# A change to a kernel

A Trainium2 kernel in raw Bass. Each change is traced through the code before it is run; then its result is given, and at the end why.

## The inputs

From the reference program:

~~~python
D_MODEL = 1024
BATCH = 1
SEQ = 256
DEPTH = 2
DEC_BATCH = 1
DEC_SEQ = 64
PAST_LEN = 256
CHUNK = 64
MLA_HEADS = 8
Q_RANK = 256
KV_RANK = 256
NOPE_DIM = 64
ROPE_DIM = 32
V_DIM = 64
ROPE_THETA = 10000.0
Q_BLOCK = 128
ATTN_SCALE = (NOPE_DIM + ROPE_DIM) ** -0.5
MLSTM_HEADS = 4
MLSTM_DH = 128
MLSTM_WIDTH = MLSTM_HEADS * MLSTM_DH
GMLP_GROUPS = 4
GMLP_DG = 128
GMLP_WIDTH = GMLP_GROUPS * GMLP_DG
GMLP_CHUNK = 128
BRANCH_WIDTH = 512
N_BRANCH = 3
N_EXPERTS = 16
N_GROUPS = 4
EXPERTS_PER_GROUP = N_EXPERTS // N_GROUPS
TOP_K = 2
D_EXPERT = 256
D_SHARED = 256
DN_ALPHA = (2 * DEPTH) ** 0.25
DN_BETA = (8 * DEPTH) ** -0.25
EPS = 1e-5
IN_SIZES = (Q_RANK, KV_RANK, ROPE_DIM, MLSTM_WIDTH, MLSTM_WIDTH, MLSTM_WIDTH,
            MLSTM_HEADS, MLSTM_HEADS, MLSTM_WIDTH, GMLP_WIDTH, GMLP_WIDTH, N_BRANCH * D_MODEL)
D_IN = sum(IN_SIZES)
FGATE_OFF = sum(IN_SIZES[:7])
kernel_name = 'streaming_hybrid_mla_mlstm_gmlp_moe'
~~~

The reference program's inputs, by name, type and shape:

~~~text
x_prompt: float32 [1, 256, 1024]
x_sample: float32 [1, 64, 1024]
cache_mla_ckv: float32 [2, 1, 256, 256]
cache_mla_krope: float32 [2, 1, 256, 32]
state_mlstm_c: float32 [2, 1, 4, 128, 128]
state_mlstm_n: float32 [2, 1, 4, 128]
state_mlstm_m: float32 [2, 1, 4]
w_in: float32 [2, 1024, 6696]
b_in: float32 [2, 6696]
q_norm_g: float32 [2, 256]
kv_norm_g: float32 [2, 256]
w_uq: float32 [2, 256, 768]
w_ukv: float32 [2, 256, 1024]
gmlp_ln_g: float32 [2, 512]
gmlp_ln_b: float32 [2, 512]
gmlp_ws: float32 [2, 4, 128, 128]
gmlp_bs: float32 [2, 4, 128]
w_branch: float32 [2, 3, 512, 1024]
w_out: float32 [2, 1024, 1024]
ln1_g: float32 [2, 1024]
ln1_b: float32 [2, 1024]
router_w: float32 [1024, 16]
router_b: float32 [16]
moe_w_gate: float32 [2, 16, 1024, 256]
moe_w_up: float32 [2, 16, 1024, 256]
moe_w_down: float32 [2, 16, 256, 1024]
shared_w_gate: float32 [2, 1024, 256]
shared_w_up: float32 [2, 1024, 256]
shared_w_down: float32 [2, 256, 1024]
ln2_g: float32 [2, 1024]
ln2_b: float32 [2, 1024]
~~~

## The kernel

This version passes the check below. Parts that the changes do not touch are left out, as marked.

~~~python
from contextlib import ExitStack
import concourse.bass as bass
import numpy as np
from concourse import mybir
F32, F16 = mybir.dt.float32, mybir.dt.float16
ALU = mybir.AluOpType
ACT = mybir.ActivationFunctionType
AXX = mybir.AxisListType.X
P = 128
DM, L = 1024, 2
TP, TS, PAST = 256, 64, 256
T = TP + TS
KD = DM // P
HEADS, NOPE, ROPE, VD, RANK = 8, 64, 32, 64, 256
MH, DH, CH, MC = 4, 128, 64, 128
GW = 512
EXPERTS, GROUPS, PER_GROUP, DE = 16, 4, 4, 256
ALPHA = (2 * L) ** 0.25
EPS = 1e-5
ATT_SCALE = (NOPE + ROPE) ** -0.5
KSCALE = DH ** -0.5
NEG = -1e30
MROW = NOPE + ROPE
KATT = MROW + 2
KEYS = PAST + T
KH = KEYS // 2
WS = 64.0
XS = 4.0
UN = 1.0 / (WS * XS)
# ... lines 30 to 35 left out
CAP = 112
# ... lines 37 to 39 left out
RAW = 8
BLK = 8 * P
FRONT = 9
M0, MPER = FRONT, 8
A0, NATT = M0 + MH * MPER, 16
# ... lines 45 to 58 left out
    def __init__(self, ctx, nc, name, per, before=0):
        self.sem, self.per, self.before = ctx.enter_context(nc.semaphore(name)), per, before
    def value(self, layer, n):
        return layer * self.per + (n + self.before)
def build_trunk(nc, d):
    with ExitStack() as ctx:
        def sb(name, shape, dt=F32):
            return ctx.enter_context(nc.sbuf_tensor(name, shape, dt))
        def sig(name, per, before=0):
            return Signal(ctx, nc, name, per, before)
        w32 = sb("w32", [P, RAW, BLK])
        whi = sb("whi", [P, SLOTS, BLK], F16)
        wlo = sb("wlo", [P, SLOTS, BLK], F16)
        xT = sb("xT", [P, KD * T])
# ... lines 73 to 75 left out
        acc = sb("acc", [P, KD * T])
# ... lines 77 to 99 left out
        gvt = arena_b[:, 12 * T:12 * T + 3 * GW].rearrange("p (i n) -> p i n", i=3)
# ... lines 101 to 108 left out
        rows = sb("rows", [P, 4 * GW])
        ws_t = sb("ws_t", [P, 4 * P])
        c_init = sb("c_init", [P, MH * (DH + 1)])
        m_init = sb("m_init", [MH, L])
        rw = sb("rw", [P, KD, EXPERTS])
        rw_hi = sb("rw_hi", [P, KD, EXPERTS], F16)
        rw_lo = sb("rw_lo", [P, KD, EXPERTS], F16)
        rb = sb("rb", [P, 3, EXPERTS])
        cosT = sb("cosT", [P, T])
        sinT = sb("sinT", [P, T])
        ident = sb("ident", [P, P])
# ... lines 120 to 122 left out
        mmask = sb("mmask", [P, T])
        scan_keep = sb("scan_keep", [MH, T])
        bs_bc = sb("bs_bc", [P, 4 * P])
        mats16 = sb("mats16", [P, 3, P], F16)
        slot_no = sb("slot_no", [P, CAP])
        exp_sel = sb("exp_sel", [P, EXPERTS * P], F16)
        rank4 = sb("rank4", [P, 3, GROUPS])
        rank16 = sb("rank16", [P, 3, EXPERTS])
        acc3 = acc[:, :].rearrange("p (n t) -> p n t", t=T)
# ... lines 132 to 140 left out
        kr_t = front3[0:ROPE, 18:20, :]
        kr = sb("kr", [MROW, KEYS])[NOPE:MROW, :]
# ... lines 143 to 148 left out
        r_x = front3[0:MH, 12:16, :]
# ... lines 150 to 161 left out
        cache = c_st[:, :, :].rearrange("p c n -> p (c n)")[:, 0:2 * PAST]
# ... lines 163 to 168 left out
        k_att = [a[:, 0:4 * KEYS].rearrange("p (n t) -> p n t", t=KEYS) for a in (acc, arena_c)]
# ... lines 170 to 185 left out
        gt_hi = sb("gt_hi", [P, 3, EXPERTS], F16)
        gt_lo = sb("gt_lo", [P, 3, EXPERTS], F16)
        gm16 = sb("gm16", [P, 3, GROUPS], F16)
        place = sb("place", [P, 3, GROUPS])
        most = sb("most", [P, 1])
        most_i = sb("most_i", [P, 1], mybir.dt.int32)
        ht, h1, h2 = mq, mk, mo
# ... lines 193 to 198 stand in the diff
        stored = sig("stored", 16 * 4, 1)
        c_stored = sig("c_stored", 32 * MH, 1)
        consts_set = sig("consts_set", 0)
        ws_masked = sig("ws_masked", 1)
        layer_in = sig("layer_in", 16 * 5)
        rows_fr = sig("rows_fr", 16)
        hi_done = sig("hi_done", NB)
# ... lines 206 to 224 left out
        r_arg = sig("r_arg", 1)
        r_exp = sig("r_exp", 1)
        cols_ps = sig("cols_ps", 1)
        cols_sb = sig("cols_sb", 1)
        rows_out = sig("rows_out", 16)
# ... lines 230 to 271 left out
        m_lo = sig("m_lo", KD)
        acc_pre = sig("acc_pre", 2)
# ... lines 274 to 283 left out
        ln_t = sig("ln_t", 2 * KD)
        rw_h = sig("rw_h", 1)
# ... lines 286 to 308 left out
        e_prod = sig("e_prod", EXPERTS, 2)
        e_hi = sig("e_hi", EXPERTS)
        e_lo = sig("e_lo", EXPERTS)
        sums = sig("sums", 8)
        gb_ps = sig("gb_ps", EXPERTS)
        u_tanh = sig("u_tanh", 2 * (EXPERTS + 1))
        u_free = sig("u_free", 2 * (EXPERTS + 1))
# ... lines 316 to 322 stand in the diff
            return bank[4 + c if c < 3 else (O0 + c) % 4]
        def gate_index(a):
            return a - 2 if a < 4 else a - 4
        def item_bank(i):
            return bank[(A0 + i) % 4]
        def item_done(l, hf, n):
            if n == 3:
# ... lines 330 to 348 left out
        def _(sp):
            H = KD // 2 * T
            def load(n):
                sp.dma_start(w32[:, n % RAW, :], d["w"][n * P:(n + 1) * P, :]
                             ).then_inc(loaded[n % RAW].sem, 16)
            load(0)
            sp.dma_start(xT[:, 0:H], d["x"][:, 0:H]).then_inc(x_in.sem, 16)
            sp.dma_start(xT[:, H:KD * T], d["x"][:, H:KD * T]).then_inc(x_in2.sem, 16)
# ... lines 357 to 372 stand in the diff
                             kv_out[:, :, :].rearrange("p k t -> p (k t)")).then_inc(stored.sem, 16)
                sp.wait_ge(kr_done.sem, kr_done.value(l, 1))
                sp.dma_start(d["kr_out"][bass.ds(l * ROPE, ROPE), :], kr[:, PAST:KEYS]
                             ).then_inc(stored.sem, 16)
                sp.wait_ge(r_arg.sem, r_arg.value(l, 1))
                sp.dma_start(d["m_out"][bass.ds(l * MH, MH), :], m_at[:, :]).then_inc(stored.sem, 16)
            def key_rows(l):
                sp.wait_ge(c_lo.sem, c_lo.value(l, 3))
                sp.dma_start(k_att[0][NOPE:MROW, :, :], kr.unsqueeze(1).broadcast_to([ROPE, 4, KEYS])
                             ).then_inc(rows_0.sem, 16)
                sp.dma_start(k_att[0][MROW:KATT, :, :],
                             d["att_mask"][:, T:T + KEYS].unsqueeze(1).broadcast_to([2, 4, KEYS])
                             ).then_inc(rows_0.sem, 16)
            def query_rows(l):
                sp.wait_ge(num_ps.sem, num_ps.value(l, MH))
                sp.dma_start(q_att[MROW:KATT, :, :, :].rearrange("p h n t -> p (h n) t"),
                             d["att_mask"][:, 0:T].unsqueeze(1).broadcast_to([2, 8, T])
                             ).then_inc(rows_0.sem, 16)
            def key_rows_1(l):
                sp.wait_ge(sp_ps.sem, sp_ps.value(l, MH))
                sp.wait_ge(g_done.sem, g_done.value(l, MH))
                sp.dma_start(k_att[1][NOPE:MROW, :, :], kr.unsqueeze(1).broadcast_to([ROPE, 4, KEYS])
                             ).then_inc(rows_1.sem, 16)
                sp.dma_start(k_att[1][MROW:KATT, :, :],
                             d["att_mask"][:, T:T + KEYS].unsqueeze(1).broadcast_to([2, 4, KEYS])
                             ).then_inc(rows_1.sem, 16)
            def layer_load(l):
                sp.wait_ge(vg_done.sem, vg_done.value(l - 1, MH))
                sp.dma_start(rows[:, :], d["rows"][bass.ds(l, 1), :].broadcast_to([P, 4 * GW])
                             ).then_inc(rows_fr.sem, 16)
                sp.wait_ge(sp_ps.sem, sp_ps.value(l - 1, MH))
                sp.dma_start(ws_t[:, :], d["ws_t"][bass.ds(l * P, P), :]).then_inc(layer_in.sem, 16)
                sp.wait_ge(g_done.sem, g_done.value(l - 1, MH))
                sp.dma_start(bs_bc[:, :], d["bs_row"][bass.ds(l, 1), :].broadcast_to([P, 4 * P])
                             ).then_inc(layer_in.sem, 16)
                sp.wait_ge(st_done.sem, st_done.value(l - 1, MH))
                sp.dma_start(c_init[:, :], d["c_init"][bass.ds(l * P, P), :]).then_inc(layer_in.sem, 16)
                sp.wait_ge(rows_1.sem, rows_1.value(l - 1, 16 * 2))
                sp.dma_start(kr[:, 0:PAST], d["krope"][bass.ds(l * ROPE, ROPE), :]
                             ).then_inc(layer_in.sem, 16)
                sp.wait_ge(num_ps.sem, num_ps.value(l - 1, MH))
                sp.wait_ge(c_stored.sem, c_stored.value(l - 1, 32 * MH))
                sp.dma_start(cache, d["cache"][bass.ds(l * P, P), :]).then_inc(layer_in.sem, 16)
            for n in range(SLOTS, L * NB):
# ... lines 417 to 422 stand in the diff
                    front_out(n // NB)
                if n % NB == M0 + RAW + 9:
                    key_rows(n // NB)
                if n % NB == A0 + RAW + 1:
                    query_rows(n // NB)
                if n % NB == A0 + RAW + 2:
                    key_rows_1(n // NB)
            for c in range(2, KD + 1, 2):
                sp.wait_ge(x_hi.sem, x_hi.value(L, c - KD))
                sp.dma_start(d["y"][:, (c - 2) * T:c * T], xT[:, (c - 2) * T:c * T]
                             ).then_inc(stored.sem, 16)
            sp.wait_ge(stored.sem, stored.value(L, 16 * 4))
            sp.wait_ge(c_stored.sem, c_stored.value(L, 0))
        @block.gpsimd
        def _(pool):
# ... lines 438 to 443 left out
            for first in (num_ps, att_done, dc_ps, h_done, g_done, s_ps, sp_ps, o_lo, t_lo, stored, c_stored,
# ... lines 445 to 448 left out
        def _(act):
            A = nc.scalar.activation
            def hi_at(l, n):
                n += l * NB
                if n < L * NB:
                    act.wait_ge(loaded[n % RAW].sem, 16 * (n // RAW + 1))
                    if n >= SLOTS:
                        act.wait_ge(blk_done.sem, n + 1 - SLOTS)
                    A(whi[:, n % SLOTS, :], w32[:, n % RAW, :], ACT.Copy, scale=WS
                      ).then_inc(hi_done.sem, 1)
            def ln_scalar(l, k, bias, between=None):
# ... lines 460 to 466 left out
                A(ln_r[:, :], var[:, 1, :], ACT.Exp, scale=-0.5).then_inc(ln_std.sem, 1)
                for c in range(KD):
                    act.wait_ge(ln_t.sem, ln_t.value(l, KD * k + c + 1))
                    if l == L - 1 and k == 1:
                        A(xT[:, c * T:(c + 1) * T], xT[:, c * T:(c + 1) * T], ACT.Identity,
                          bias=par_c[:, bias + c:bias + c + 1]).then_inc(x_hi.sem, 1)
                    else:
                        A(xhi[:, c, :], xT[:, c * T:(c + 1) * T], ACT.Identity,
                          bias=par_x[:, bias + c:bias + c + 1]).then_inc(x_hi.sem, 1)
            def square(l, k, c):
# ... lines 477 to 479 left out
                A(ysq[:, c % 4, :], acc[:, c * T:(c + 1) * T], ACT.Square).then_inc(y_sq.sem, 1)
            hi_at(0, 0)
            act.wait_ge(x_in.sem, 16)
            for c in range(KD):
                if c == KD // 2:
                    act.wait_ge(x_in2.sem, 16)
                A(xhi[:, c, :], xT[:, c * T:(c + 1) * T], ACT.Copy, scale=XS).then_inc(x_hi.sem, 1)
            for n in range(1, LEAD + 1):
                hi_at(0, n)
            act.wait_ge(consts_set.sem, N_SET)
            act.wait_ge(par_in.sem, 16)
            for l in range(0, L):
                def hi_lead(g):
# ... lines 493 to 507 stand in the diff
                    act.wait_ge(prev_set.sem, prev_set.value(l - 1, 1))
                A(par_c[:, :], layer_par, ACT.Copy)
                A(par_h[:, :], layer_par, ACT.Copy, scale=0.5)
                A(par_a[:, :], layer_par, ACT.Copy, scale=ALPHA)
                A(par_x[:, :], layer_par, ACT.Copy, scale=XS).then_inc(pars.sem, 1)
                act.wait_ge(pars.sem, pars.value(l, 1))
                for g in range(5):
# ... lines 515 to 521 left out
                    if g == 1:
                        act.wait_ge(f_abs.sem, f_abs.value(l, 1))
                        A(r_f[:, 2, :], r_f[:, 1, :], ACT.Exp, scale=-1.0)
                        act.drain()
                        A(r_f[:, 3, :], r_f[:, 2, :], ACT.Ln, bias=1.0).then_inc(f_ln.sem, 1)
                    if g == 3:
                        act.wait_ge(z_ev.sem, z_ev.value(l, 3))
                        A(ysq[:, 0:2, :], zf[:, 1:3, :], ACT.Square).then_inc(sq_c.sem, 1)
                    if g == 4:
# ... lines 531 to 536 stand in the diff
                        for k in range(2):
                            act.wait_ge(rms_ps.sem, rms_ps.value(l, k + 1))
                            A(rstd[:, k, :], bank[4 + k][:, 0:T], ACT.Ln, scale=DM / RANK,
                              bias=eps_col[:, 0:1])
                        act.drain()
# ... lines 542 to 553 stand in the diff
                                      ).then_inc(rows_in.sem, 16)
                    for n in ((), (0, 1), (2,), (3,))[i]:
                        act.wait_ge(tokv.sem, tokv.value(l, n + 1))
                        A(gvt[:, 0:2, n * P:(n + 1) * P], gvt[:, 0:2, n * P:(n + 1) * P],
                          ACT.Gelu_apprx_tanh)
                        A(gvt[0:TS, 2, n * P:(n + 1) * P], gvt[0:TS, 2, n * P:(n + 1) * P],
                          ACT.Gelu_apprx_tanh).then_inc(gv_act.sem, 1)
                act.wait_ge(gv_var.sem, gv_var.value(l, 1))
                A(stat[:, :, 2:3], stat[:, :, 1:2], ACT.Sqrt, bias=eps_col[:, 0:1]).then_inc(gv_std.sem, 1)
                def latents_hi():
                        act.wait_ge(layer_in.sem, layer_in.value(l, 80))
                        A(kv_hi[:, :, 0:PAST], cache.rearrange("p (k t) -> p k t", k=2), ACT.Copy,
# ... lines 566 to 570 left out
                        A(kv_hi[:, 0, PAST:KEYS], znorm[:, 2, :], ACT.Copy,
                          scale=par_x[:, C_KVG:C_KVG + 1])
                        A(kv_hi[:, 1, PAST:KEYS], znorm[:, 3, :], ACT.Copy,
                          scale=par_x[:, C_KVG + 1:C_KVG + 2]).then_inc(c_hi.sem, 1)
                def latents_out():
                        act.wait_ge(stored.sem, stored.value(l, 0))
# ... lines 577 to 580 left out
                for h in range(0, MH):
                    g0 = h * MPER + M0
                    def evac(step, dst, func, par_t, col, scale=UN):
                        act.wait_ge(blk_done.sem, blk_done.value(l, g0 + (step + 1)))
                        A(dst, bank[(M0 + step) % 4][:, 0:T], func, scale=scale,
# ... lines 586 to 597 left out
                    for i, (t0, n) in enumerate(TILES):
                        a = A(dec_w[0:n, i, 0:n], mrow_m[0:n, bass.ds(h * T + t0, n)], ACT.Exp,
# ... lines 600 to 631 left out
                act.dma_start(d["gv_out"][bass.ds(l * TS, TS), :], gvt[0:TS, 2, :]).then_inc(stored.sem, 16)
# ... lines 633 to 650 left out
                def v_out_hi(hf):
                    if hf:
                        act.wait_ge(stored.sem, stored.value(l, 16 * 4))
# ... lines 654 to 668 left out
                def exps(u):
# ... lines 670 to 673 left out
                    if u % 3 < 2:
                        A(prob[:, 0:P], b[:, 0:P], ACT.Exp, scale=ATT_SCALE,
                          bias=sm[:, 2:3], accum_out=sm[:, 4:5])
                        A(prob[:, P:3 * P], b[:, P:3 * P], ACT.Exp, scale=ATT_SCALE,
                          bias=sm[:, 3:4], accum_out=sm[:, 5:6]).then_inc(p_exp.sem, 1)
                    else:
                        A(prob[:, 0:T], b[:, 0:T], ACT.Exp, scale=ATT_SCALE,
# ... lines 681 to 737 left out
                gate_tanh(15)
                out_hi(3)
                for k in range(0, 3):
                    for j in range(4):
                        hi_at(l, k * 4 + (B0 + j + LEAD))
                for c in range(KD):
                    act.wait_ge(m_used.sem, m_used.value(l, 17 + c))
# ... lines 745 to 760 stand in the diff
                act.preload_act_table_set(LN_EXP)
                square(l, 0, KD - 1)
                ln_scalar(l, 0, C_L1B, lambda: hi_lead(U0))
                act.preload_act_table_set(EXP_TANH)
                UPB = [(U0 + j) % 4 for j in range(4)]
                UE = 2 * (EXPERTS + 1)
                def x_tokens(j):
# ... lines 768 to 772 left out
                for i, b in enumerate((4, 5, 7)):
                    a = A(rt[:, 0, i, :], bank[b][:, i * EXPERTS:(i + 1) * EXPERTS], ACT.Exp, scale=-UN)
# ... lines 775 to 787 left out
                def acc_start(c):
                    a = A(acc[:, c * T:(c + 1) * T], xT[:, c * T:(c + 1) * T], ACT.Identity,
                          scale=ALPHA / XS, bias=par_a[:, C_L1B + c:C_L1B + c + 1])
                    if c == KD - 1:
                        a.then_inc(acc_pre.sem, 1)
# ... lines 793 to 921 left out
        def _(dve):
            V = nc.vector
            def lo_at(l, n):
                n += l * NB
                if n < L * NB:
                    dve.wait_ge(hi_done.sem, n + 1)
                    V.scalar_tensor_tensor(wlo[:, n % SLOTS, :], w32[:, n % RAW, :], WS,
                                           whi[:, n % SLOTS, :], ALU.mult, ALU.subtract
                                           ).then_inc(lo_done.sem, 1)
            def ln_vector(l, k, gain, bias, between=None):
                last = l == L - 1 and k == 1
                par_g = par_c if last else par_x
                def centred(c):
                    V.tensor_tensor(acc[:, c * T:(c + 1) * T], acc[:, c * T:(c + 1) * T],
                                    bank[MEAN_BANK][:, 0:T], ALU.subtract)
                def scaled(c):
                    V.scalar_tensor_tensor(xT[:, c * T:(c + 1) * T], acc[:, c * T:(c + 1) * T],
                                           par_g[:, gain + c:gain + c + 1], ln_r[:, :], ALU.mult, ALU.mult
                                           ).then_inc(ln_t.sem, 1)
                def split(c):
                    dve.wait_ge(x_hi.sem, x_hi.value(l, KD * k + c + 1))
                    V.scalar_tensor_tensor(xlo[:, c, :], xT[:, c * T:(c + 1) * T],
# ... lines 944 to 965 stand in the diff
            def residual(l, k, c, b):
                V.scalar_tensor_tensor(acc[:, c * T:(c + 1) * T], b[:, 0:T], UN,
                                       acc[:, c * T:(c + 1) * T], ALU.mult, ALU.add
                                       ).then_inc(y_done.sem, 1)
                late = k == 1 and c > 3
                if late and c > 4 or not late and c:
                    n = c - 1 if late else c
                    if n <= SUMMED[k]:
                        dve.drain()
                        a = V.tensor_tensor(var[:, 0, :], acc[:, 0:T] if n == 1 else var[:, 0, :],
# ... lines 976 to 982 stand in the diff
                if k == 1 and c in (2, 3):
                    add_square(l, k, c - 1)
                if k == 1 and c == 3:
                    add_square(l, k, c)
                if k == 1 and c == KD - 2:
                    add_square(l, k, 4)
                if k == 1 and c == KD - 1:
                    add_square(l, k, 5)
                    add_square(l, k, 6)
            def add_square(l, k, c):
                dve.wait_ge(y_sq.sem, y_sq.value(l, KD * k + c + 1))
                dve.drain()
                V.tensor_tensor(var[:, 1, :], ysq[:, 0, :] if c == 1 else var[:, 1, :], ysq[:, c % 4, :],
                                ALU.add).then_inc(sq_sum.sem, 1)
            lo_at(0, 0)
            for c in range(KD):
                dve.wait_ge(x_hi.sem, c + 1)
                V.scalar_tensor_tensor(xlo[:, c, :], xT[:, c * T:(c + 1) * T], XS, xhi[:, c, :],
# ... lines 1001 to 1004 left out
            for l in range(0, L):
# ... lines 1006 to 1016 left out
                dve.wait_ge(consts_in.sem, 16 * N_CONST)
                dve.wait_ge(stored.sem, stored.value(l, 0))
                V.tensor_scalar(scan_drop, scan_keep[:, :], -1.0, -NEG, ALU.add, ALU.mult)
                V.tensor_copy(m_at[:, 5:6], m_init[:, bass.ds(l, 1)])
# ... lines 1021 to 1024 left out
                V.tensor_tensor_scan(r_b, scan_keep[:, :], r_f[:, 0, :], 0.0, ALU.mult, ALU.add)
# ... lines 1026 to 1037 left out
                m_p = m_at[:, 0:2].unsqueeze(2).broadcast_to([MH, 2, MC])
# ... lines 1039 to 1042 left out
                V.tensor_scalar(r_x[:, 0, :], r_m, -1.0, None, ALU.mult)
                dve.drain()
                def chunks(ap):
                    return ap.rearrange("p (c t) -> p c t", t=MC)
                V.tensor_tensor(chunks(r_x[:, 1, 0:TP]), chunks(r_x[:, 0, 0:TP]), m_p, ALU.add)
                V.tensor_scalar(r_x[:, 1, TP:T], r_x[:, 0, TP:T], m_at[:, 5:6], None, ALU.add)
                V.tensor_tensor(r_x[:, 2, :], r_x[:, 0, :], r_b, ALU.subtract)
                V.tensor_tensor(chunks(r_x[:, 3, 0:TP]), chunks(r_a[:, 0:TP]),
                                chunks(r_x[:, 0, 0:TP])[:, :, MC - 1:MC].broadcast_to([MH, 2, MC]), ALU.add)
# ... lines 1052 to 1057 stand in the diff
                dve.drain()
                V.tensor_tensor(kr[:, PAST:KEYS], kr_t[:, 0, :], kr_t[:, 1, :], ALU.add
                                ).then_inc(kr_done.sem, 1)
                def tok_out(b, dst2, dst1, row, last):
                    V.scalar_tensor_tensor(dst2, bank[b][:, 0:2 * P].rearrange("p (i n) -> p i n", i=2),
                                           UN, row.unsqueeze(1).broadcast_to([P, 2, P]), ALU.mult,
                                           ALU.add)
                    V.scalar_tensor_tensor(dst1, bank[b][TS:P, 2 * P:3 * P], UN, row[TS:P, :],
# ... lines 1066 to 1069 left out
                dve.wait_ge(rows_fr.sem, rows_fr.value(l, 16))
                for i in range(4):
                    if i < 3:
                        lo_lead(6 + i)
                    if i == 1:
                        for k in range(2):
                            dve.wait_ge(rms_std.sem, rms_std.value(l, k + 1))
                            V.tensor_tensor(znorm[:, 2 * k:2 * k + 2, :], zf[:, 1 + 2 * k:3 + 2 * k, :],
                                            rstd[:, k:k + 1, :].broadcast_to([P, 2, T]), ALU.mult
                                            ).then_inc(z_norm.sem, 1)
                    dve.wait_ge(blk_done.sem, blk_done.value(l, 6 + i))
                    tok_out((5 + i) % 4, gvt[:, 0:2, i * P:(i + 1) * P],
                            gvt[0:TS, 2, i * P:(i + 1) * P],
                            rows[:, i * P:(i + 1) * P], tokv)
# ... lines 1084 to 1092 left out
                V.tensor_tensor(rows_m, rows_m, mmask[:, :].unsqueeze(1).broadcast_to([P, MH, T]), ALU.add
# ... lines 1094 to 1096 left out
                def latents_lo():
                        dve.wait_ge(c_hi.sem, c_hi.value(l, 1))
                        V.scalar_tensor_tensor(kv_lo[:, :, 0:PAST], cache.rearrange("p (k t) -> p k t", k=2),
                                               XS, kv_hi[:, :, 0:PAST], ALU.mult, ALU.subtract
                                               ).then_inc(c_lo.sem, 1)
                        ws3 = ws_t[:, :].rearrange("p (n t) -> p n t", t=P)
                        V.tensor_tensor(ws3, ws3, mats16[:, 1:2, :].broadcast_to([P, 4, P]), ALU.mult
# ... lines 1104 to 1110 left out
                        V.scalar_tensor_tensor(kv_lo[:, 0, PAST:KEYS], znorm[:, 2, :],
                                               par_x[:, C_KVG:C_KVG + 1], kv_hi[:, 0, PAST:KEYS], ALU.mult,
                                               ALU.subtract)
                        V.scalar_tensor_tensor(kv_lo[:, 1, PAST:KEYS], znorm[:, 3, :],
                                               par_x[:, C_KVG + 1:C_KVG + 2], kv_hi[:, 1, PAST:KEYS], ALU.mult,
                                               ALU.subtract).then_inc(c_lo.sem, 1)
                for h in range(0, MH):
                    g0 = h * MPER + M0
# ... lines 1119 to 1134 left out
                    tok_out((M0 + 2) % 4, v_tok[:, 0:2, :], v_tok[0:TS, 2, :],
                            rows[:, bass.ds(h * P + GW, P)], tokv)
# ... lines 1137 to 1158 left out
                    V.tensor_copy(c_st[:, 4, :], c_init[:, bass.ds(h * W1, W1)])
# ... lines 1160 to 1176 left out
                    for i, (t0, n) in enumerate(TILES):
                        V.scalar_tensor_tensor(vg[0:n, i, :], gvt[0:n, i, bass.ds(h * P, P)],
                                               stat[0:n, i, 0:1], rows[0:n, bass.ds(h * P + 2 * GW, P)],
                                               ALU.subtract, ALU.mult)
                    dve.drain()
                    for i, (t0, n) in enumerate(TILES):
                        V.scalar_tensor_tensor(vg[0:n, i, :], vg[0:n, i, :], stat[0:n, i, 3:4],
                                               rows[0:n, bass.ds(h * P + 3 * GW, P)], ALU.mult, ALU.add)
# ... lines 1185 to 1203 left out
                    bs_h = bs_bc[:, bass.ds(h * P, P)]
                    V.tensor_tensor(gout[:, 0:TP].rearrange("p (n t) -> p n t", t=P),
                                    bank[6][:, 0:TP].rearrange("p (n t) -> p n t", t=P),
                                    bs_h.unsqueeze(1).broadcast_to([P, 2, P]), ALU.add)
# ... lines 1208 to 1221 left out
                def rotate(hf):
                    for n, (dst, tab) in enumerate(((rot_c, cosT), (rot_s, sinT))):
                        dve.wait_ge(*item_done(l, hf, n))
                        V.scalar_tensor_tensor(dst[:, :], item_bank(ITEM0[hf] + n)[:, 0:T], UN,
                                               tab[:, :], ALU.mult, ALU.mult).then_inc(rot_ev.sem, 1)
                def rotated(hf):
                    dve.drain()
                    for j in range(4):
                        rs = slice(ROPE * j, ROPE * (j + 1))
# ... lines 1231 to 1317 left out
                for n, k in enumerate(BRANCHES):
                    for j in range(4):
# ... lines 1320 to 1322 left out
                        for i in range(2):
                            c = 2 * j + i
                            if n == 0:
                                V.scalar_tensor_tensor(acc[:, c * T:(c + 1) * T],
# ... lines 1327 to 1334 left out
                            V.tensor_tensor(acc[:, c * T:(c + 1) * T], acc[:, c * T:(c + 1) * T],
                                            mtmp[c % 2][:, :], ALU.add).then_inc(m_used.sem, 1)
                for c in range(KD):
                    dve.wait_ge(m_hi.sem, m_hi.value(l, c + 1))
                    V.scalar_tensor_tensor(mlo[:, c, :], acc[:, c * T:(c + 1) * T], UN * XS / 2,
                                           mhi[:, c, :], ALU.mult, ALU.subtract).then_inc(m_lo.sem, 1)
                lo_lead(O0)
                V.memset(gate_hi, 0.0)
                V.memset(gate_lo, 0.0)
# ... lines 1344 to 1351 stand in the diff
                        lo_lead(O0 + c + 1)
                ln_vector(l, 0, C_L1G, C_L1B, lambda: lo_lead(U0))
                UPB = [(U0 + j) % 4 for j in range(4)]
                UE = 2 * (EXPERTS + 1)
                dve.wait_ge(r_e.sem, r_e.value(l, 1))
                S, SB, SM, EQ, KY, O1, O2 = range(1, 8)
                V.tensor_scalar(rt[:, S], rt[:, 0], 1.0, None, ALU.add)
# ... lines 1359 to 1361 left out
                V.tensor_tensor(rt[:, SB], rt[:, S], rb[:, :, :], ALU.add)
# ... lines 1363 to 1373 left out
                V.tensor_tensor(g3(2), g3(0), rg[:, 1, :, 0:1].broadcast_to([P, 3, GROUPS]), ALU.is_equal)
                dve.drain()
                V.tensor_tensor(g3(3), g3(2), rank4[:, :, :], ALU.mult)
# ... lines 1377 to 1379 left out
                V.tensor_tensor(g3(4), g3(3), rg[:, 1, :, 1:2].broadcast_to([P, 3, GROUPS]), ALU.is_equal)
# ... lines 1381 to 1385 left out
                V.tensor_tensor(rt[:, SM].rearrange("p i (g q) -> p (i g) q", q=PER_GROUP), v4,
                                g3(5).rearrange("p i g -> p (i g)").unsqueeze(2).broadcast_to(
# ... lines 1388 to 1394 left out
                for g in range(GROUPS):
                    a = V.tensor_tensor(
                        one_hot[:, g * 3 * CAP:(g + 1) * 3 * CAP].rearrange("p (i n) -> p i n", i=3),
                        slot_no[:, :].unsqueeze(1).broadcast_to([P, 3, CAP]),
                        place[:, :, g:g + 1].broadcast_to([P, 3, CAP]), ALU.is_equal)
                a.then_inc(oh_set.sem, 1)
                V.tensor_copy(most_i[:, :], most[:, :]).then_inc(most_set.sem, 1)
                for n, o in enumerate((O1, O2)):
# ... lines 1403 to 1405 left out
                    V.tensor_tensor(rt[:, EQ], rt[:, SM],
                                    rg[:, 6, :, n:n + 1].broadcast_to([P, 3, EXPERTS]), ALU.is_equal)
                    dve.drain()
                    V.tensor_tensor(rt[:, KY], rt[:, EQ], rank16[:, :, :], ALU.mult)
# ... lines 1410 to 1412 left out
                    V.tensor_tensor(rt[:, o], rt[:, KY],
                                    rg[:, 6, :, 2 + n:3 + n].broadcast_to([P, 3, EXPERTS]), ALU.is_equal)
# ... lines 1415 to 1427 left out
                V.tensor_tensor(rt[:, O2], rt[:, O1], rg[:, 7, :, 1:2].broadcast_to([P, 3, EXPERTS]),
# ... lines 1429 to 1468 left out
                def half_out(hf):
                    dve.wait_ge(acc_pre.sem, acc_pre.value(l, 2))
# ... lines 1471 to 1474 left out
                with dve.If(fits):
# ... lines 1476 to 1484 left out
                    for ee in range(0, EXPERTS // 2):
                        for e2 in range(2):
# ... lines 1487 to 1502 left out
                            V.tensor_tensor(two(h2[:, 0:W2]), two(h1[:, 0:W2]),
                                            bank[4 + 2 * e2][:, 0:CAP].unsqueeze(1).broadcast_to(
# ... lines 1505 to 1562 left out
        def _(pe):
# ... lines 1564 to 1595 left out
            def unread(b, n):
                for _ in range(n):
                    M(bank[b][:, 0:T], mats16[:, 0, :], exp_sel[:, 0:T], start=True, stop=True)
            def stats(l, k):
                pe.wait_ge(y_sum.sem, y_sum.value(l, k + 1))
                M(bank[MEAN_BANK][:, 0:T], ones_dm[:, :], var[:, 0, :], start=True, stop=False)
                for c in range(SUMMED[k] + 1, KD):
                    pe.wait_ge(y_done.sem, y_done.value(l, KD * k + c + 1))
                    a = M(bank[MEAN_BANK][:, 0:T], ones_dm[:, :], acc[:, c * T:(c + 1) * T], start=False,
# ... lines 1605 to 1630 left out
            for l in range(0, L):
# ... lines 1632 to 1669 left out
                for h in range(0, MH):
                    g0 = h * MPER + M0
                    def zb(step, freed_z, freed_v=None):
# ... lines 1673 to 1675 left out
                        return (l, g0 + step, slot(l, g0 + step), (M0 + step) % 4)
                    z_block(*zb(0, 3, 1))
                    z_block(*zb(1, 4, 2))
                    if h == 0:
                        pe.wait_ge(consts_in.sem, 16 * N_CONST)
                        pe.wait_ge(r_exp.sem, r_exp.value(l, 1))
                        for j, src in enumerate((r_a, r_x[:, 3, :])):
                            for i, (t0, m) in enumerate(TILES):
                                c0 = (3 * j + i) * MH
                                a = TR(bank[7][0:m, c0:c0 + MH], src[:, t0:t0 + m], ident[0:MH, 0:MH])
# ... lines 1686 to 1690 left out
                    for i, (t0, n) in enumerate(TILES):
                        a = TR(bank[4][0:n, i * P:(i + 1) * P], mk[:, t0:t0 + n], ident[:, :])
# ... lines 1693 to 1721 left out
                    for i, (t0, n) in enumerate(TILES):
                        off = h * P
                        a = M(bank[6][:, t0:t0 + n], vg[0:n, i, :], ws_t[0:n, bass.ds(off, n)],
# ... lines 1725 to 1764 left out
                def scores(u):
# ... lines 1766 to 1778 left out
                    if r < 2:
                        hh = 2 * p + r
                        for q in range(2):
                            a = M(b[:, P * q:P * q + P * (q + 1)],
                                  q_att[0:KATT, hf, hh, P * q:P * (q + 1)],
                                  k_att[hf][0:KATT, hh, PAST:PAST + P * (q + 1)], start=True, stop=True)
                    else:
                        for r_ in range(2):
                            hh = 2 * p + r_
                            for o, k0, n in ((0, 0, PAST), (PAST, PAST + TP, TS)):
# ... lines 1789 to 1791 left out
                def transposes(u):
# ... lines 1793 to 1795 left out
                    for i in range(3):
                        n = P if u % 3 < 2 or i < 2 else TS
                        for y in range(2):
                            a = M(bank[6][0:n, i * P:(i + 1) * P], prob_h[:, u % 2, y, i * P:i * P + n],
                                  mats16[:, 0, :], start=(y == 0), stop=(y == 1))
# ... lines 1801 to 1849 left out
                for n, k in enumerate(BRANCHES):
# ... lines 1851 to 1853 left out
                    for j in range(4):
                        ready(l, n * 4 + (B0 + j))
                        for i in range(2):
                            c = 2 * j + i
                            if n == 0 and c < 4:
                                pe.wait_ge(*item_freed(l, 30 + c))
                            pe.wait_ge(m_used.sem, m_used.value(l, n * 8 + (c - 3)))
                            a = group(item_bank(34 + c)[:, 0:T], range(4 * i, 4 * i + 4), slot(l, B0 + j),
# ... lines 1862 to 1867 stand in the diff
                    for c in range(3):
                        for w in (whi, wlo):
                            M(out_bank(c)[:, 0:T], w[:, slot(l, O0 + c), k * P:(k + 1) * P],
                              mhi[:, k, :], start=(k == 0 and w is whi), stop=False)
                for c in range(3):
                    for k in range(KD):
                        if c == 0:
                            pe.wait_ge(m_lo.sem, m_lo.value(l, k + 1))
# ... lines 1876 to 1890 left out
                EYE, LE, ONE = (mats16[:, n, :] for n in range(3))
                pe.wait_ge(rw_l.sem, rw_l.value(l, 1))
                ready(l, U0 + 2)
                def router(k, passes):
                    for i in range(3):
                        t0 = min(i * P, T - P)
                        for x, w in passes:
                            a = M(bank[(4, 5, 7)[i]][:, i * EXPERTS:(i + 1) * EXPERTS], x[:, k, t0:t0 + P],
                                  w[:, k, :], start=(k == 0 and x is xhi and w is rw_hi),
# ... lines 1900 to 1902 left out
                for k in range(KD):
                    pe.wait_ge(x_hi.sem, x_hi.value(l, k + 1))
                    hi_passes(places, k)
                    router(k, ((xhi, rw_hi), (xhi, rw_lo)))
                for k in range(KD):
                    pe.wait_ge(x_split.sem, x_split.value(l, k + 1))
                    a = router(k, ((xlo, rw_hi),))
# ... lines 1910 to 1939 left out
                def gate_rows(out, e, col, W):
                    M(out, exp_sel[:, bass.ds(e * P, P)], gate_hi[:, bass.ds(col, W)], start=True,
                      stop=False)
                    M(out, exp_sel[:, bass.ds(e * P, P)], gate_lo[:, bass.ds(col, W)], start=False,
# ... lines 1944 to 1973 left out
                with pe.If(fits):
# ... lines 1975 to 1981 left out
                    for gg in range(0, GROUPS // 2):
                        for g2 in range(2):
# ... lines 1984 to 1986 left out
                            for i in range(3):
                                t0, n = TILES[i]
                                a = M(bank[7][0:CAP, t0:t0 + n],
                                      one_hot[:, bass.ds(g * (3 * CAP) + i * CAP, CAP)],
                                      mats16[:, 0, P - n:P], start=True, stop=True)
# ... lines 1992 to 2069 left out
                with pe.Else():
# ... lines 2071 to 2074 left out
                    for i in range(3):
                        a = TR(bank[6][0:EXPERTS, i * P:(i + 1) * P], rt[:, 7, i, :], ident[:, :])
# ... lines 2077 to 2106 left out
def _blocks(inp):
# ... lines 2108 to 2110 left out
    half = ROPE // 2
    swap = np.r_[half:ROPE, 0:half]
    zin = np.cumsum([0, RANK, RANK, ROPE, 512, 512, 512, MH, MH, 512, 512, 512])
    cq, ckv, kr, q, k, v, gi, gf, go, gu, gv, gt = (int(n) for n in zin)
    def cols(i):
# ... lines 2116 to 2118 left out
        gate[2 * ROPE:3 * ROPE] = kr + np.arange(ROPE)
        gate[3 * ROPE:P] = kr + swap
# ... lines 2121 to 2127 left out
    for h in range(MH):
        for n, c in enumerate(heads[h] + gts[3 * h:3 * h + 3]):
            z[M0 + MPER * h + n] = c
# ... lines 2131 to 2133 left out
    for l in range(L):
# ... lines 2135 to 2150 left out
        uq = inp["w_uq"][l].reshape(RANK, HEADS, NOPE + ROPE)
# ... lines 2152 to 2173 left out
    rows = np.stack([inp["b_in"][:, gv:gv + 512], inp["b_in"][:, v:v + 512],
                     inp["gmlp_ln_g"], inp["gmlp_ln_b"]], 1)
    return out.reshape(L * NB * P, BLK), par.reshape(P, L * NPAR), rows.reshape(L, 4 * GW)
def _constants():
    half = ROPE // 2
    pos = np.r_[0:TP, PAST:PAST + TS].astype(np.float32)
    inv = (np.float32(10000.0) ** (-np.arange(half, dtype=np.float32) / half)).astype(np.float32)
    ang = pos[None, :] * inv[:, None]
    cos, sin = np.cos(ang), np.sin(ang)
    s, t = np.arange(P)[:, None], np.arange(T)[None, :]
    tt = t % P
    mmask = np.where((s <= tt) & (s // MC == tt // MC), 0, NEG)
    keep = np.broadcast_to(np.arange(T) % MC != 0, (MH, T))
    att = np.zeros((2, T + KEYS))
    for n in range(2):
        att[n, n * P:n * P + CH] = 1
        att[n, T + PAST + n * P + CH:T + PAST + (n + 1) * P] = NEG
    sel = np.zeros((P, EXPERTS, P), np.float16)
    sel[np.arange(EXPERTS), np.arange(EXPERTS)] = 1
    c = dict(
        cos=np.tile(np.concatenate([cos, cos]), (4, 1)), sin=np.tile(np.concatenate([-sin, sin]), (4, 1)),
        ident=np.eye(P), mmask=mmask, scan_keep=keep,
        att_mask=att,
        rank4=np.broadcast_to(np.arange(GROUPS, 0, -1), (P, 3, GROUPS)),
        rank16=np.broadcast_to(np.arange(EXPERTS, 0, -1), (P, 3, EXPERTS)))
    c["slot_no"] = np.broadcast_to(np.arange(1, CAP + 1), (P, CAP))
    c = {n: np.ascontiguousarray(a, dtype=np.float32) for n, a in c.items()}
    c["mats16"] = np.stack([np.eye(P), np.triu(np.ones((P, P))), np.ones((P, P))], 1).astype(np.float16)
    c["exp_sel"] = sel.reshape(P, EXPERTS * P)
    return c
_OUTS = dict(y=(P, KD * T), ckv=(L * P, 2 * T), kr_out=(L * ROPE, T), m_out=(L * MH, 8),
             gv_out=(L * TS, GW), c_prompt=(L * MH * P, DH + 1), c_sample=(L * MH * P, DH + 1))
def kernel(**inputs):
# ... lines 2207 to 2209 left out
    w, par, rows = _blocks(inp)
# ... lines 2211 to 2213 left out
    arrays = dict(
        x=x.T.reshape(KD, P, T).transpose(1, 0, 2).reshape(P, KD * T), w=w, par=par, rows=rows,
        rb=np.tile(inp["router_b"], 3), rw=inp["router_w"].reshape(KD, P, EXPERTS).transpose(1, 0, 2),
        m_init=inp["state_mlstm_m"][:, 0].T, c_init=c0.transpose(0, 2, 1, 3).reshape(L * P, -1),
        cache=inp["cache_mla_ckv"][:, 0].reshape(L, PAST, 2, P).transpose(0, 3, 2, 1).reshape(L * P, -1),
        krope=inp["cache_mla_krope"][:, 0].transpose(0, 2, 1).reshape(L * ROPE, PAST),
        ws_t=inp["gmlp_ws"].transpose(0, 3, 1, 2).reshape(L * P, -1),
        bs_row=inp["gmlp_bs"].reshape(L, -1), **_constants())
# ... lines 2222 to 2226 left out
    d["head_rows"] = nc.dram_tensor("head_rows", (1, 3 * MH * T), F32, kind="Internal").ap()
# ... lines 2228 to 2232 left out
    kr = o["kr_out"].reshape(L, ROPE, T).transpose(0, 2, 1).reshape(L, 1, T, ROPE)
# ... lines 2234 to 2236 left out
    return (c(y[None, :TP]), c(y[None, TP:]), c(ckv[:, :, :TP]), c(kr[:, :, :TP]),
            c(cp[..., :DH].swapaxes(3, 4)), c(cp[..., DH]), c(m[..., 4]),
            c(ckv[:, :, TP:]), c(kr[:, :, TP:]), c(cs[..., :DH].swapaxes(3, 4)), c(cs[..., DH]),
            c(m[..., 6]), c(o["gv_out"].reshape(L, 1, TS, GW)))
~~~

## The check

Each version is built for the chip and then run in the instruction-level simulator with its race detector on. The run must end, and the outputs must be finite and agree with the reference within bounds. A version can fail by a data race, a semaphore race, a deadlock, NaN or inf, wrong values, a read of memory that it has not written, or a refusal by the build. The simulator fills memory that was never written with NaN and refuses most reads of bytes that still belong to an earlier tile.

## Change 1, to the kernel above

~~~diff
--- before.py
+++ after.py
@@ -193,6 +193,8 @@
         bank = [ctx.enter_context(nc.psum_tensor(f"bank{i}", [P, 512], F32)) for i in range(8)]
         loaded = [sig(f"loaded{s}", 0) for s in range(RAW)]
         consts_in = sig("consts_in", 0)
+        tables_in = sig("tables_in", 0)
+        router_in = sig("router_in", 0)
         x_in = sig("x_in", 0)
         x_in2 = sig("x_in2", 0)
         par_in = sig("par_in", 0)
@@ -316,7 +318,7 @@
         u_prod = sig("u_prod", 2 * (EXPERTS + 1))
         u_hi = sig("u_hi", 2 * (EXPERTS + 1))
         u_lo = sig("u_lo", 2 * (EXPERTS + 1))
-        N_CONST = 13
+        N_CONST = 4
         SUMMED = (KD - 2, KD - 3)
         MEAN_BANK, SQ_BANK = 6, (5, 7)
         def out_bank(c):
@@ -357,16 +359,25 @@
             for n in range(1, SLOTS):
                 load(n)
             sp.dma_start(par[:, :], d["par"]).then_inc(par_in.sem, 16)
-            for dst, name in ((ident[:, :], "ident"), (mmask[:, :], "mmask"),
-                              (scan_keep[:, :], "scan_keep"), (mats16[:, :, :], "mats16"),
-                              (slot_no[:, :], "slot_no"),
-                              (m_init[:, :], "m_init"),
-                              (cosT[:, :], "cos"), (sinT[:, :], "sin"),
-                              (rw[:, :, :], "rw"), (exp_sel[:, :], "exp_sel"),
-                              (rank4[:, :, :], "rank4"), (rank16[:, :, :], "rank16")):
+            for dst, name in ((ident[:, :], "ident"), (scan_keep[:, :], "scan_keep"), (m_init[:, :], "m_init"),
+                              (mats16[:, :, :], "mats16")):
                 sp.dma_start(dst, d[name]).then_inc(consts_in.sem, 16)
-            sp.dma_start(rb[:, :, :].rearrange("p a e -> p (a e)"),
-                         d["rb"].partition_broadcast(P)).then_inc(consts_in.sem, 16)
+            def front_load():
+                for dst, name in ((mmask[:, :], "mmask"), (cosT[:, :], "cos"), (sinT[:, :], "sin")):
+                    sp.dma_start(dst, d[name]).then_inc(tables_in.sem, 16)
+                sp.dma_start(rows[:, :], d["rows"][0:1, :].broadcast_to([P, 4 * GW])).then_inc(rows_fr.sem, 16)
+            def head_load():
+                for dst, src in ((cache, d["cache"][0:P, :]), (kr[:, 0:PAST], d["krope"][0:ROPE, :]),
+                                 (ws_t[:, :], d["ws_t"][0:P, :]),
+                                 (bs_bc[:, :], d["bs_row"][0:1, :].broadcast_to([P, 4 * P])),
+                                 (c_init[:, :], d["c_init"][0:P, :])):
+                    sp.dma_start(dst, src).then_inc(layer_in.sem, 16)
+            def router_load():
+                for dst, name in ((rw[:, :, :], "rw"), (exp_sel[:, :], "exp_sel"), (slot_no[:, :], "slot_no"),
+                                  (rank4[:, :, :], "rank4"), (rank16[:, :, :], "rank16")):
+                    sp.dma_start(dst, d[name]).then_inc(router_in.sem, 16)
+                sp.dma_start(rb[:, :, :].rearrange("p a e -> p (a e)"),
+                             d["rb"].partition_broadcast(P)).then_inc(router_in.sem, 16)
             def front_out(l):
                 sp.wait_ge(kv_set.sem, kv_set.value(l, 1))
                 sp.dma_start(d["ckv"][bass.ds(l * P, P), :],
@@ -417,6 +428,12 @@
                 if n >= RAW:
                     sp.wait_ge(lo_done.sem, n - RAW + 1)
                 load(n)
+                if n == RAW:
+                    front_load()
+                if n == RAW + 2:
+                    head_load()
+                if n == M0 + RAW:
+                    router_load()
                 if n % NB == U0 and n < NB * (L - 1):
                     layer_load(n // NB + 1)
                 if n % NB == M0 + RAW + 6:
@@ -493,15 +510,6 @@
                     hi_at(l, g + LEAD)
                 act.preload_act_table_set(LN_EXP)
                 act.wait_ge(x_split.sem, x_split.value(l, 0))
-                if l == 0:
-                    act.dma_start(rows[:, :], d["rows"][0:1, :].broadcast_to([P, 4 * GW])
-                                  ).then_inc(rows_fr.sem, 16)
-                for dst, src in () if l else ((cache, d["cache"][bass.ds(l * P, P), :]),
-                                 (kr[:, 0:PAST], d["krope"][bass.ds(l * ROPE, ROPE), :]),
-                                 (ws_t[:, :], d["ws_t"][bass.ds(l * P, P), :]),
-                                 (bs_bc[:, :], d["bs_row"][bass.ds(l, 1), :].broadcast_to([P, 4 * P])),
-                                 (c_init[:, :], d["c_init"][bass.ds(l * P, P), :])):
-                    act.dma_start(dst, src).then_inc(layer_in.sem, 16)
                 layer_par = par[:, bass.ds(l * NPAR, NPAR)]
                 if l:
                     A(par_p[:, :], par_a[:, C_L2B:C_L2B + KD], ACT.Copy).then_inc(prev_set.sem, 1)
@@ -531,6 +539,12 @@
                         act.wait_ge(z_ev.sem, z_ev.value(l, 5))
                         A(ysq[:, 2:4, :], zf[:, 3:5, :], ACT.Square).then_inc(sq_c.sem, 1)
                 for i in range(4):
+                    if i == 1:
+                        act.wait_ge(r_arg.sem, r_arg.value(l, 1))
+                        A(r_x[:, 1:4, :], r_x[:, 1:4, :], ACT.Exp).then_inc(r_exp.sem, 1)
+                        act.wait_ge(r_exp.sem, r_exp.value(l, 1))
+                        act.dma_start(d["head_rows"].rearrange("o (j h t) -> (o h) j t", j=3, h=MH),
+                                      r_x[:, 0:3, :]).then_inc(rows_out.sem, 16)
                     if i < 3:
                         hi_lead(6 + i)
                     if i == 1:
@@ -542,12 +556,6 @@
                         for k in range(2):
                             A(rstd[:, k, :], rstd[:, k, :], ACT.Exp, scale=-0.5
                               ).then_inc(rms_std.sem, 1)
-                        act.wait_ge(r_arg.sem, r_arg.value(l, 1))
-                        A(r_x[:, 1:4, :], r_x[:, 1:4, :], ACT.Exp).then_inc(r_exp.sem, 1)
-                        act.wait_ge(r_exp.sem, r_exp.value(l, 1))
-                        act.dma_start(d["head_rows"].rearrange("o (j h t) -> (o h) j t", j=3, h=MH),
-                                      r_x[:, 0:3, :]).then_inc(rows_out.sem, 16)
-                    if i == 2:
                         act.wait_ge(rows_out.sem, rows_out.value(l, 16))
                         act.dma_start(arena_b[:, 0:3 * MH * T],
                                       d["head_rows"].broadcast_to([P, 3 * MH * T])
@@ -745,16 +753,17 @@
                     A(mhi[:, c, :], acc[:, c * T:(c + 1) * T], ACT.Copy, scale=UN * XS / 2
                       ).then_inc(m_hi.sem, 1)
                 hi_lead(O0)
-                act.wait_ge(m_lo.sem, m_lo.value(l, KD))
-                if l:
-                    for c in range(KD):
+                act.wait_ge(stored.sem, stored.value(l, 16 * 4))
+                act.wait_ge(router_in.sem, 16 * 6)
+                A(rw_hi[:, :, :], rw[:, :, :], ACT.Copy, scale=WS).then_inc(rw_h.sem, 1)
+                for c in range(KD):
+                    act.wait_ge(m_lo.sem, m_lo.value(l, c + 1))
+                    if l:
                         a = A(acc[:, c * T:(c + 1) * T], xT[:, c * T:(c + 1) * T], ACT.Identity,
                               scale=ALPHA / XS, bias=par_p[:, c:c + 1])
-                    a.then_inc(acc_pre.sem, 1)
-                else:
-                    A(acc[:, :], xT[:, :], ACT.Copy, scale=ALPHA).then_inc(acc_pre.sem, 1)
-                act.wait_ge(stored.sem, stored.value(l, 16 * 4))
-                A(rw_hi[:, :, :], rw[:, :, :], ACT.Copy, scale=WS).then_inc(rw_h.sem, 1)
+                    else:
+                        a = A(acc[:, c * T:(c + 1) * T], xT[:, c * T:(c + 1) * T], ACT.Copy, scale=ALPHA)
+                a.then_inc(acc_pre.sem, 1)
                 for c in range(KD - 1):
                     hi_lead(O0 + c + 1)
                     square(l, 0, c)
@@ -944,22 +953,21 @@
                                            par_x[:, bias + c:bias + c + 1], xhi[:, c, :],
                                            ALU.add, ALU.subtract).then_inc(x_split.sem, 1)
                 dve.wait_ge(ln_musq.sem, ln_musq.value(l, k + 1))
-                for c in range(2):
-                    centred(c)
+                centred(0)
                 dve.wait_ge(ln_ps.sem, ln_ps.value(l, k + 1))
                 V.tensor_tensor(var[:, 0, :], bank[SQ_BANK[k]][:, 0:T], mu[:, 1, :], ALU.subtract)
                 dve.drain()
                 V.tensor_scalar(var[:, 0, :], var[:, 0, :], 0.0, None, ALU.max).then_inc(ln_var.sem, 1)
                 if between is not None:
                     between()
-                centred(2)
+                dve.drain()
                 dve.wait_ge(ln_std.sem, ln_std.value(l, k + 1))
                 for c in range(KD):
-                    if c in (2, 5):
+                    if c in (1, 3, 5, 7):
                         dve.drain()
                     scaled(c)
-                    if c + 3 < KD:
-                        centred(c + 3)
+                    for n in (1, 2) if c == 0 else (c + 2,) if c < 6 else ():
+                        centred(n)
                 if not last:
                     for c in range(KD):
                         split(c)
@@ -976,7 +984,7 @@
                                             acc[:, n * T:(n + 1) * T], ALU.add)
                         if n == SUMMED[k]:
                             a.then_inc(y_sum.sem, 1)
-                if k == 0 and c > 1:
+                if k == 0 and 1 < c < KD - 1:
                     add_square(l, k, c - 1)
                 if k == 0 and c == KD - 1:
                     add_square(l, k, c)
@@ -1052,6 +1060,7 @@
                 V.tensor_scalar(r_x[:, 3, TP:T], r_a[:, TP:T], r_x[:, 0, T - 1:T], None, ALU.add
                                 ).then_inc(r_arg.sem, 1)
                 lo_lead(5)
+                dve.wait_ge(tables_in.sem, 16 * 3)
                 dve.wait_ge(z_ev.sem, z_ev.value(l, 1))
                 V.tensor_tensor(kr_t[:, 0, :], zf[2 * ROPE:3 * ROPE, 0, :], cosT[2 * ROPE:3 * ROPE, :], ALU.mult)
                 V.tensor_tensor(kr_t[:, 1, :], zf[3 * ROPE:P, 0, :], sinT[3 * ROPE:P, :], ALU.mult)
@@ -1344,8 +1353,11 @@
                 dve.wait_ge(rw_h.sem, rw_h.value(l, 1))
                 V.scalar_tensor_tensor(rw_lo[:, :, :], rw[:, :, :], WS, rw_hi[:, :, :], ALU.mult,
                                        ALU.subtract).then_inc(rw_l.sem, 1)
+                dve.wait_ge(router_in.sem, 16 * 6)
                 dve.wait_ge(acc_pre.sem, acc_pre.value(l, 1))
                 for c in range(KD):
+                    if c == KD - 1:
+                        add_square(l, 0, c - 1)
                     dve.wait_ge(blk_done.sem, blk_done.value(l, O0 + c + 1))
                     residual(l, 0, c, out_bank(c))
                     if c < KD - 1:
@@ -1862,6 +1874,7 @@
                                       lambda part, kt: (br_lo if part else br_hi)[
                                           :, bass.ds((k * 4 + kt) * T, T)])
                         a.then_inc(blk_done.sem, 1)
+                pe.wait_ge(router_in.sem, 16 * 6)
                 ready(l, O0 + 2)
                 for k in range(KD):
                     pe.wait_ge(m_hi.sem, m_hi.value(l, k + 1))
~~~

### Trace

1. Hunks in order.
 - New semaphores `tables_in`, `router_in`. `N_CONST` goes from 13 to 4.
 - SP sends ident, scan_keep, m_init and mats16 up front. `front_load` (mmask, cos, sin, rows), `head_load` (cache, kr, ws_t, bs_bc, c_init) and `router_load` (rw, exp_sel, slot_no, rank4, rank16, rb) run at n = 8, 10 and 17.
 - ACT loses the layer-0 DMAs of rows and of the five layer inputs.
 - ACT does the exp of `r_x` and the store to `head_rows` at the top of i == 1. The load into `arena_b` moves from i == 2 to the end of i == 1.
 - ACT computes `rw_hi` before the acc seed, and the seed waits on `m_lo` per column.
 - DVE reorders `centred`/`scaled`, and `add_square(6)` moves in front of the wait for output block 7.
 - DVE waits `tables_in` and `router_in`; PE waits `router_in` before block O0.

2. Counts. Constants: 4 DMAs on `consts_in`, matched by `16 * N_CONST` = 64. Tables: 3 DMAs, `16 * 3` = 48. Router: 5 in the loop plus `rb` = 6, waited as 96. `layer_in`: 5 DMAs = 80 = `value(0, 80)`. `rows_fr`: 16. Total 4 + 3 + 6 = 13, the old number. Each wait asks for its semaphore's full layer total, so no partial completion can satisfy it.

3. Does SP reach the new loads? n == 8 occurs only if SLOTS <= 8. A larger SLOTS would make the first unguarded loop overwrite `w32` slots, so it holds. At n = 8 SP waits lo_done >= 1, met by `lo_at(0, 0)`; at n = 10, lo_done >= 3; at n = 17, lo_done >= 10. The first blocking store wait, `front_out`, is at n = 23, after all three. DVE waits `tables_in` after `lo_lead(5)`, far past lo_done 1. `rows_fr` also rides on n = 8, `layer_in` on n = 10. Block 9's low half is many blocks ahead of O0, where `router_in` is first waited. No cycle.

4. Who reads each moved constant first? mmask, cosT and sinT: printed readers are all DVE, after `tables_in`. ident: PE after `consts_in` at h == 0. scan_keep and m_init: DVE after `consts_in`. rw: ACT after `router_in`; DVE reads it after `rw_h`, which follows that ACT wait. rb, rank4, rank16, slot_no: DVE after its own wait. exp_sel: `gate_rows` on PE after `router_in`. `unread` also reads `exp_sel[:, 0:T]`; its calls are in left-out lines. A call ahead of O0 in layer 0 could be unordered with the DMA, but no printed line shows one.

5. Layer-0 destinations on the SP queue. rows, ws_t, bs_bc, c_init and kr are separate buffers with no printed earlier writer; cache lies in `c_st`, first touched by `V.tensor_copy(c_st[:, 4, :], ...)` in the heads, after `c_lo` work on the cache. Layer 1's increments come after `vg_done`, `sp_ps` and `g_done` of layer 0, so the layer-0 waits cannot be met by them.

6. `r_x` exp earlier. DVE increments `r_arg` before `lo_lead(5)`; nothing on that printed path needs ACT past g == 1 and the lead casts. ACT at i == 1 has already issued hi_lead(6). Exp is in the LN_EXP set with Ln. The store follows a wait on `r_exp`, and the reload follows `rows_out` 16. Data order in DRAM is kept.

7. Does the earlier load into `arena_b[:, 0:12T]` hit live bytes? The removed gap held tokv waits for n = 0, 1 and hi_lead(8). gvt starts at 12T, so it is disjoint. `r_x` in front3 is still transposed by PE with no wait for the load into `arena_b`, in the kernel before the change too, and that version passes, which places front3 outside that region. xhi feeds blocks through the heads, so it is not there either. Layer-0 uses are over by the `x_split` wait that opens layer 1. The exact aliases are left out; no printed one conflicts.

8. acc seed. Column c is read by ACT for `mhi` (same engine, earlier) and by DVE for `mlo[:, c]`, which increments `m_lo` to c+1. ACT then waits c+1 and writes column c. Trips 0, 4 and 7 wait 1, 5 and 8. `a` ends on c = 7 and gives the single `acc_pre` increment; DVE waits value 1. The scales match the removed text. The `stored` wait is already met in `v_out_hi(1)`, so moving it adds no blocking.

9. LN order on DVE, where the vector page says that the pipeline flush does not protect a same-engine read-after-write. centred(0), a drain, then scaled(0), centred(1), centred(2). c=1: drain, scaled(1), centred(3). c=2: scaled(2), drained at 1, then centred(4). c=3: drain, scaled(3), centred(5). c=4: scaled(4), drained at 3, centred(6). c=5: drain, scaled(5), centred(7). c=6: scaled(6), drained at 5. c=7: drain, scaled(7). All eight columns are centred once and drained before use.

10. Bank 6 is read by `centred` until c = 5 instead of c = 4. PE is released by x_hi 1 in both versions, and the router uses banks 4, 5, 7 while UPB is 0 to 3. Bank 6 is not written on the printed path. ACT's use of the mean is over at `ln_musq`.

11. Squares. Residual c = 2..6 adds squares 1..5; the caller adds 6 ahead of blk_done O0+8; residual 7 adds 7. Does add_square(6) block? It needs ACT's square 6, which follows hi_lead(O0+7); DVE's `lo_lead(O0 + 7)` at c = 6 already waited for that cast, and y_done 7 came from residual 6. ysq slot 2 was consumed by add_square(2). The sequence 1..7 and the `sq_sum` counts are unchanged; each add drains first.

12. Weighing. No printed fault was found. The riskiest new access is the `exp_sel` load late in the stream: the printed PE readers are closed by `pe.wait_ge(router_in.sem, 16 * 6)`, with the calls of `unread` as the remaining doubt, and the earlier `arena_b` load second. The forecast is a pass, with a data race as the alternative.

Verdict before the run: it passes the check (chance of passing: 80 in 100).

### Result

The version passed the check. It also gave the right result on a Trainium2 chip.

## Why change 1 passed

A near version failed with a data race:

~~~text
RaceCondition: Single-core race (core 0)
READ(acc) without proper synchronization with prior op WRITE(acc) which is DVE instruction #489, but this READ is only synchronized with DVE instructions through #487.
Prior Instruction I-5330 : DVE TensorTensor out=[dt.float32@acc_set+1600:[[2560, 128], [1, 320]]] in=[dt.float32@acc_set+1600:[[2560, 128], [1, 320]], dt.float32@bank6_set:[[512, 128], [1, 320]]] op=AluOpType.subtract 
[cut]
~~~

From that version to this one:

~~~diff
--- before.py
+++ after.py
@@ -964,5 +964,5 @@
                 dve.wait_ge(ln_std.sem, ln_std.value(l, k + 1))
                 for c in range(KD):
-                    if c in (1, 3, 6):
+                    if c in (1, 3, 5, 7):
                         dve.drain()
                     scaled(c)
~~~

The easiest place to break is the rewritten normalisation loop on DVE, where `scaled(c)` reads the `acc` column that `centred(c)` wrote on the same engine. Each column needs a wait or an explicit drain between the two. With `if c in (1, 3, 5, 7):`, columns 1 and 2 are covered by the drain at 1, columns 3 and 4 at 3, columns 5 and 6 at 5, and column 7 at 7. Column 0 is covered by the `dve.drain()` ahead of the `ln_std` wait.

The near version drained at 1, 3 and 6. Its message names a subtract with `bank6_set` into `acc_set+1600`; 1600 / 320 is 5, so this is `centred(5)`, issued after `scaled(3)`. No drain stood between it and `scaled(5)`, likely the reader, since the message cuts that side off. The kernel before the change drained at 2 and 5, which covered its longer lead of three columns.

The deciding rule is the message's: a DVE read needs synchronization with the earlier DVE write. The vector page agrees that the pipeline flush does not make such a read safe, but its measurements found that one intervening DVE op removed the stale read. Here `scaled(4)` and `centred(6)` intervene, so the checker is stricter. The near version on a chip: not run.

The trace in hindsight. The forecast was right. Step 9 decided it: it walked all eight columns and placed a drain between each `centred` and its `scaled`, including the drain at 5 that the near version lacked. Step 4's doubt about `unread` and `exp_sel`, step 5's order of the first `c_st` write, and step 7's placement of front3 and xhi against `arena_b` rested on left-out lines. The pass shows no race the checker reports there; the chip run adds only that its result was right.

To carry over. When a software-pipelined loop on DVE changes how far the producer runs ahead, list for every index the trip that writes it, the trip that reads it and the drain between them. Drain trips that suited the old lead need not suit the new one.
